# A change to a kernel

A Trainium2 kernel in raw Bass. Each change is traced through the code before it is run; then its result is given, and at the end why.

## The inputs

From the reference program:

~~~python
D_MODEL = 1024
BATCH = 1
SEQ = 256
DEPTH = 1
HEAD_DIM = 64
MOBA_HEADS = 4
MOBA_BLOCK = 256
MOBA_TOPK = 3
MOBA_Q_CHUNK = 32
FOX_HEADS = 4
ATTN_Q_BLOCK = 128
CONV_CH = 256
CONV_K = 31
MLA_HEADS = 4
MLA_Q_LORA = 256
MLA_KV_LORA = 128
MLA_NOPE = 64
MLA_ROPE = 32
MLA_V = 64
ROPE_THETA = 10000.0
BRANCH_W = 256
N_BRANCH = 4
N_GROUPS = 4
EXPERTS_PER_GROUP = 8
N_EXPERTS = N_GROUPS * EXPERTS_PER_GROUP
TOPK_IN_GROUP = 2
EXPERT_FF = 256
MOE_ROW_BLOCK = 128
NORM_EPS = 1e-6
NEG_INF = -1e30
MOBA_W = MOBA_HEADS * HEAD_DIM
FOX_W = FOX_HEADS * HEAD_DIM
IN_COLS = 3 * MOBA_W + 3 * FOX_W + FOX_HEADS + 2 * CONV_CH + MLA_Q_LORA + MLA_KV_LORA + MLA_ROPE
kernel_name = "hybrid_moba_fox_conv_mla_hmoe"
_drawn_inputs = setup_inputs
def setup_inputs(seed: int = 0) -> dict:
    key = jax.random.key(seed)
    ks = jax.random.split(key, 26)
    f32 = jnp.float32
    nrm = lambda k, shape, sc: jax.random.normal(k, shape, f32) * sc
    L = DEPTH
    return {
        "x": nrm(ks[0], (BATCH, SEQ, D_MODEL), 1.0),
        "norm1_g": 1.0 + nrm(ks[1], (L, D_MODEL), 0.02),
        "w_in": nrm(ks[2], (L, D_MODEL, IN_COLS), D_MODEL ** -0.5),
        "b_forget": 4.0 + nrm(ks[3], (L, FOX_HEADS), 0.5),
        "conv_w": nrm(ks[4], (L, CONV_K, CONV_CH), CONV_K ** -0.5),
        "conv_b": nrm(ks[5], (L, CONV_CH), 0.02),
        "conv_ln_g": 1.0 + nrm(ks[6], (L, CONV_CH), 0.02),
        "conv_ln_b": nrm(ks[7], (L, CONV_CH), 0.02),
        "mla_gq": 1.0 + nrm(ks[8], (L, MLA_Q_LORA), 0.02),
        "mla_wuq": nrm(ks[9], (L, MLA_Q_LORA, MLA_HEADS * (MLA_NOPE + MLA_ROPE)), MLA_Q_LORA ** -0.5),
        "mla_gkv": 1.0 + nrm(ks[10], (L, MLA_KV_LORA), 0.02),
        "mla_wukv": nrm(ks[11], (L, MLA_KV_LORA, MLA_HEADS * (MLA_NOPE + MLA_V)), MLA_KV_LORA ** -0.5),
        "w_gate": nrm(ks[12], (L, N_BRANCH, D_MODEL, D_MODEL), D_MODEL ** -0.5),
        "b_gate": nrm(ks[13], (L, N_BRANCH, D_MODEL), 0.02),
        "w_branch": nrm(ks[14], (L, N_BRANCH, BRANCH_W, D_MODEL), BRANCH_W ** -0.5),
        "w_out": nrm(ks[15], (L, D_MODEL, D_MODEL), D_MODEL ** -0.5),
        "norm2_g": 1.0 + nrm(ks[16], (L, D_MODEL), 0.02),
        "w_router_group": nrm(ks[17], (L, D_MODEL, N_GROUPS), D_MODEL ** -0.5),
        "b_router_group": nrm(ks[18], (L, N_GROUPS), 0.01),
        "w_router_expert": nrm(ks[19], (L, D_MODEL, N_EXPERTS), D_MODEL ** -0.5),
        "b_router_expert": nrm(ks[20], (L, N_EXPERTS), 0.01),
        "w_exp_gate": nrm(ks[21], (L, N_EXPERTS, D_MODEL, EXPERT_FF), D_MODEL ** -0.5),
        "w_exp_up": nrm(ks[22], (L, N_EXPERTS, D_MODEL, EXPERT_FF), D_MODEL ** -0.5),
        "w_exp_down": nrm(ks[23], (L, N_EXPERTS, EXPERT_FF, D_MODEL), EXPERT_FF ** -0.5),
        "final_g": 1.0 + nrm(ks[24], (D_MODEL,), 0.02),
    }
def setup_inputs(seed=0):
    import zlib
    import numpy as np
    out = dict(_drawn_inputs(seed))
    spreads = {}
    factors = {'conv_ln_b': 15.98,
     'mla_gq': 3.167,
     'mla_gkv': 4.641,
     'b_gate': 3.142,
     'b_router_group': 14.304,
     'b_router_expert': 27.202,
     'final_g': 23.252,
     'b_forget': 24.696,
     'conv_b': 5.073,
     'conv_ln_g': 8.0,
     'norm2_g': 4.47}
    for name, (base, spread) in spreads.items():
        noise = np.random.default_rng([zlib.crc32(name.encode()), seed]).standard_normal(out[name].shape)
        drawn = base * np.exp(spread * noise) if base else spread * noise
        out[name] = __import__('jax').numpy.asarray(drawn.astype(out[name].dtype))
    for name, factor in factors.items():
        out[name] = (out[name] * factor).astype(out[name].dtype)
    return out
~~~

## The kernel

This version passes the check below. Parts that the changes do not touch are left out, as marked.

~~~python
from contextlib import ExitStack
import numpy as np
import concourse.bass as bass
from concourse import mybir
F32 = mybir.dt.float32
F32R = mybir.dt.float32r
I32 = mybir.dt.int32
ALU = mybir.AluOpType
ACT = mybir.ActivationFunctionType
AXX = mybir.AxisListType.X
P = 128
D = 1024
T = 256
TT = T // P
KD = D // P
# ... lines 16 to 26 left out
STATIC = 8
WIDE = 16
CAP_WIDE, CAP_NARROW = 64, 32
STEPS = 6
GROUPS = 2 * STEPS
RING = 18
# ... lines 33 to 36 left out
SLOT = 2 * D
# ... lines 38 to 40 left out
PARTW = 4 * 260
NPART = 4
W_IN_UNITS = [("cq", 2052, 2308), ("ckv", 2308, 2468), ("fox_v", 1280, 1540), ("fox_q", 768, 1024),
# ... lines 44 to 46 left out
NIN = len(W_IN_UNITS)
# ... lines 48 to 52 left out
APART_AT = NIN + 14
# ... lines 54 to 64 left out
for _n, _c in (("ident", P), ("tri", 256), ("iota", STEP_SLOTS), ("down", EG),
# ... lines 66 to 70 left out
def shape_tables():
# ... lines 72 to 90 left out
    put("down", np.arange(EG) - 100)
    return t
def after(engine, semaphore, value):
    if not isinstance(value, int) or value > 0:
        engine.wait_ge(semaphore, value)
def trunk_kernel(nc, A, out):
    ctx = ExitStack()
    with ctx:
# ... lines 99 to 103 left out
        def alias(name, of, at, n, dt):
            return nc.alloc_sbuf_tensor_at(name, [P, n], dt, offset=placed[of] + 4 * at)[:, :]
        names = """params_in ident_in tables_in norm_in norm2_in wmla_in bias_in router_in final_in
# ... lines 107 to 116 left out
            rank_ps total_ps counts_sb sel_ready gather_ps xe_ready order_ready over_ready
            wselt_ps selt_sb hid_ps hid_t hid_ready hidt_ps hidt_sb y_ps y_hi y_split o_ps o_free
# ... lines 119 to 124 left out
        exp_in = [ctx.enter_context(nc.semaphore(f"exp_in{i}")) for i in range(RING)]
        EX = sb("expert_slots", [P, 12 * SLOT])
        mixer_area = 6 * SLOT
        def ex(slot):
            return EX[:, slot * SLOT:(slot + 1) * SLOT]
        def area(at, n):
            return EX[:, mixer_area + at:mixer_area + at + n]
# ... lines 132 to 146 left out
        SELT = sb("select_t", [P, 2, T], F32R)
# ... lines 148 to 151 left out
        def carver(area_ap, size):
            used = [0]
            def carve(n, start=None):
                if start is not None:
# ... lines 156 to 184 left out
        UPAD = mx(2 * 286).rearrange("p (j t) -> p j t", j=2)
# ... lines 186 to 204 left out
        HTTV = mo(512)
        HTT = HTTV.rearrange("p (a j c) -> p a j c", a=2, j=2)
        RANK = mo(TT * NE).rearrange("p (t e) -> p t e", t=TT)
        WT = mo(TT * NE).rearrange("p (t e) -> p t e", t=TT)
        last_at = SCR_N - 4 * SLOT
        assert mo.used() <= last_at
        def last(i, n=1):
            return SCR[:, last_at + i * SLOT:last_at + (i + n) * SLOT]
        YOUT = last(1).rearrange("p (t d) -> p t d", t=TT)
        FG = last(2)[:, 0:D]
# ... lines 215 to 226 stand in the diff
        RB_O32 = 20 + 9 * 2 + 2 * 8 + 8 * 16 + 64
        RB = ro(320)
        ORD = ro(1300)
        vv = carver(VEC[:, :], 258)
        PAR = vv(NROWS)
# ... lines 232 to 249 left out
        gap = NPART * PARTW - SLOT - 2 * D
        LIST = alias("expert_list", "w_parts", NPART * PARTW + 2 * D, gap, I32)
        dd = carver(alias("destinations", "w_parts", 2 * D, gap, F32), gap)
# ... lines 253 to 255 left out
        AT = dd(4 * STEPS).rearrange("p (n c t) -> p n c t", c=2, t=TT)
        def par(name, i=0):
            c = ROWS[name] + i
            return PAR[:, c:c + 1]
        bank = [ctx.enter_context(nc.psum_tensor(f"bank{i}", [P, 512], F32)) for i in range(8)]
# ... lines 261 to 266 stand in the diff
        w_out_v = A["w_out"][0].rearrange("(m p) n -> p m n", p=P)
        e_gate = A["w_exp_gate"][0].rearrange("e (p k) f -> e p (k f)", k=KD)
        e_up = A["w_exp_up"][0].rearrange("e (p k) f -> e p (k f)", k=KD)
        e_down = A["w_exp_down"][0].rearrange("e (p j) d -> e p (j d)", j=2)
        def unit_dma(n):
            raw = RAW[n % NRAW]
            if n < NIN:
                _, a, b = W_IN_UNITS[n]
# ... lines 275 to 289 left out
        def part(w, q, cols=slice(0, 1024)):
            at = (q % NPART) * PARTW
            return w[:, at + cols.start:at + cols.stop]
        def part_copies(q):
            n, h = divmod(q, 2)
# ... lines 295 to 308 left out
        def part_slice(w, q, where):
            a, b, k = where
            if k is None:
                return part(w, q, slice(a, b))
            return part(w, q).rearrange("p (k n) -> p k n", k=k)[:, :, a:b]
        def tiles(n, pair):
            if n < 4:
                return [(4 * n + 2 * pair + e, CAP_WIDE * e, CAP_WIDE) for e in range(2)]
            return [(WIDE + 8 * (n - 4) + 4 * pair + e, CAP_NARROW * e, CAP_NARROW) for e in range(4)]
# ... lines 318 to 330 stand in the diff
        PAIRS = [(3, 0), (3, 1), (1, 0), (1, 1), (0, 0), (0, 1)]
        block = ctx.enter_context(nc.Block())
        def f32(ap):
            return ap.bitcast(F32)
        def stripes(ap):
# ... lines 336 to 339 left out
        def _(sp):
            for t in range(TT):
                sp.dma_start(H[:, t, :], x_v[:, t, :]).then_inc(x_tile_in[t], 16)
            def load_unit(n):
                if n >= NRAW:
                    sp.wait_ge(s.w_lo, 2 * (n - NRAW) + 2)
                dst, src = unit_dma(n)
                sp.dma_start(dst, src).then_inc(raw_in[n % NRAW], 16)
            def load_branch(g):
                if g >= NRAW:
                    sp.wait_ge(s.branch_ps, g - NRAW + 1)
                dst, src = branch_dma(g)
                sp.dma_start(dst, src).then_inc(branch_in[g % NRAW], 16)
            def load_expert(i, expert):
                sp.dma_start(ring_slot(i % RING), (e_gate, e_up, e_down)[LOADS[i][1]][expert]).then_inc(exp_in[i % RING], 16)
            def rows(name):
                return ROWP[ROWS[name]:ROWS[name] + {"conv_w": 62, "b_gate": 32, "gkv": 1}.get(name, 2), :]
            for n in range(UNITS):
# ... lines 358 to 378 left out
                    sp.dma_start(BR[:, 0:4], A["b_router_group"][0].partition_broadcast(P)).then_inc(s.bias_in, 16)
                    sp.dma_start(BR[:, 4:36], A["b_router_expert"][0].partition_broadcast(P)).then_inc(s.bias_in, 16)
                if PREFETCH_AT <= n < PREFETCH_AT + 6:
                    load_expert(n - PREFETCH_AT, LOADS[n - PREFETCH_AT][0])
                if n == APART_AT:
# ... lines 384 to 400 stand in the diff
                if kind < 2:
                    sp.wait_ge(s.hid_ps, g + 1)
                else:
                    sp.wait_ge(s.y_ps, 2 * g + 2)
            for i in range(RING, LOAD_OF[STATIC, 0]):
                freed(i)
                load_expert(i, LOADS[i][0])
# ... lines 408 to 416 stand in the diff
                freed(i)
                load_expert(i, expert[position])
            count = sp.value_load(LIST[0:1, NE:NE + 1], min_val=0, max_val=MAX_OVER)
            with sp.If(count > 0):
                with sp.Fori(0, count) as j:
                    sp.wait_ge(s.hid_ps, j * 2 + GROUPS)
                    sp.wait_ge(s.y_ps, j * 4 + 2 * GROUPS)
                    for u in range(2):
                        e = sp.value_load(LIST[0:1, bass.ds(j * 2 + (NE + 1 + u), 1)], min_val=0, max_val=NE - 1)
                        for kind, slot in ((0, 2 * u), (1, 2 * u + 1), (2, 4 + u)):
                            sp.dma_start(ring_slot(slot), (e_gate, e_up, e_down)[kind][e]).then_inc(exp_in[slot], 16)
            sp.end_ifs()
            sp.wait_ge(s.hid_ps, GROUPS)
# ... lines 430 to 435 left out
        def _(pool):
# ... lines 437 to 439 left out
                nc.gpsimd.memset(KB[b], 0.0).then_inc(s.zeros_ready, 1)
            nc.gpsimd.memset(KPE, 0.0).then_inc(s.zeros_ready, 1)
            nc.gpsimd.memset(UPAD[:, :, 0:30], 0.0).then_inc(s.zeros_ready, 1)
            pool.wait_ge(s.wmla_in, 96)
            wq = WUQ[:, :, 256:384].rearrange("p j (h c) -> p j h c", h=HEADS)
# ... lines 445 to 450 stand in the diff
            act.dma_start(G1, A["norm1_g"][0].rearrange("(p k) -> p k", k=KD)).then_inc(s.norm_in, 16)
            def root(dst, total, count):
                return nc.scalar.activation(dst, total, ACT.Sqrt, bias=EPSV, scale=1.0 / count)
            def warm_roots():
# ... lines 455 to 462 left out
            def split_hi(q):
                n = q // 2
                act.wait_ge(raw_in[n % NRAW], raw_count(n))
                if q >= NPART:
                    act.wait_ge(s.part_done, q - NPART + 1)
                    act.wait_ge(s.w_lo, q - NPART + 1)
                for where, raw in part_copies(q):
                    ins = nc.scalar.activation(part_slice(WH, q, where), raw, ACT.Copy)
                ins.then_inc(s.w_hi, 1)
            split_hi(0)
            act.wait_ge(s.norm_in, 16)
            for b in range(4):
                act.wait_ge(s.xt_ps, b + 1)
                for k in (2 * b, 2 * b + 1):
                    nc.scalar.activation(XH[:, k * T:(k + 1) * T], bank[4 + b][:, (k % 2) * T:(k % 2 + 1) * T], ACT.Copy,
# ... lines 478 to 499 left out
            def projection(n):
                kind = W_IN_UNITS[n][0]
                pb = (PA, PB)[n % 2]
                b = 1 if kind.startswith("fox") else 0
                act.wait_ge(s.part_done, 2 * n + 2)
                if kind.endswith("q"):
# ... lines 506 to 511 left out
                    ins.then_inc(s.proj_evac, 1)
            def merged_hi(m):
                act.wait_ge(s.merged, NGATE - 8 + m // 2 + 1)
                for i in (m, m + 1):
                    nc.scalar.activation(MH[:, i * T:(i + 1) * T], M[:, i * T:(i + 1) * T], ACT.Copy, scale=0.5)\
# ... lines 517 to 524 stand in the diff
                        act.wait_ge(s.tmp_mul, g)
                    i, u = BRANCHES[g // 4], g % 4
                    for m in range(2):
# ... lines 528 to 533 stand in the diff
                    nc.scalar.activation(TMPA, PA[:, :], ACT.Square).then_inc(s.cq_sq, 1)
                if n == 2:
                    act.wait_ge(s.part_done, 4)
                    nc.scalar.activation(CKV, PB[:, 0:T], ACT.Copy).then_inc(s.ckv_sb, 1)
                    nc.scalar.activation(TMPB[:, 0:T], PB[:, 0:T], ACT.Square).then_inc(s.ckv_sq, 1)
# ... lines 539 to 564 left out
                split_hi(2 * n + 3)
# ... lines 566 to 578 left out
            for q in range(2 * (NIN + NGATE) + 4, 2 * UNITS):
                split_hi(q)
# ... lines 581 to 596 left out
            act.wait_ge(s.router_exp, 3)
            nc.scalar.activation(RB[:, 18:20], RB[:, 16:18], ACT.Exp).then_inc(s.router_exp, 1)
            def step(n):
                for pair in range(2):
                    after(act, s.hid_ps, n * 2 + pair + 1)
# ... lines 602 to 608 stand in the diff
                        after(act, s.selt_sb, n * 2 + pair + 1)
                        nc.scalar.activation(y_part(WH, pair, half), bank[2 + half][:, :], ACT.Copy,
                                             scale=WS[:, pair:pair + 1]).then_inc(s.y_hi, 1)
            for n in range(STEPS):
                step(n)
            act.wait_ge(s.over_ready, 1)
            count = act.value_load(LIST[0:1, NE:NE + 1], min_val=0, max_val=MAX_OVER)
            with act.If(count > 0):
                with act.Fori(0, count) as j:
                    step(j + STEPS)
            act.end_ifs()
            act.wait_ge(s.warm, 2)
            warm_roots()
            for t in range(TT):
                act.wait_ge(s.o_free, count * 4 + (4 * STEPS + 2 * t))
# ... lines 624 to 628 left out
        def _(dve):
# ... lines 630 to 639 left out
            def split_lo(q):
                dve.wait_ge(s.w_hi, q + 1)
                for where, raw in part_copies(q):
                    ins = V.tensor_tensor(part_slice(WL, q, where), raw, f32(part_slice(WH, q, where)), ALU.subtract)
                ins.then_inc(s.w_lo, 1)
            split_lo(0)
            for k in range(KD):
                dve.wait_ge(s.x_hi, 2 * (k // 2) + 2)
                V.scalar_tensor_tensor(XL[:, k * T:(k + 1) * T], bank[4 + k // 2][:, (k % 2) * T:(k % 2 + 1) * T],
# ... lines 649 to 651 left out
            def conv_steps(count):
                for _ in range(count):
                    k, j = divmod(steps[0], 2)
# ... lines 655 to 659 left out
                    src = UPAD[:, j, k:k + T]
                    if k == 0:
                        ins = V.tensor_scalar(CACC[:, j, :], src, w, None, ALU.mult)
                    else:
                        ins = V.scalar_tensor_tensor(CACC[:, j, :], src, w, CACC[:, j, :], ALU.mult, ALU.add)
                    ins.then_inc(s.conv_acc, 1)
                    steps[0] += 1
            def logits(p):
# ... lines 668 to 674 left out
                for qt in range(2):
                    for h in range(2):
# ... lines 677 to 684 left out
                        elif b == 1:
# ... lines 686 to 718 left out
                    V.tensor_tensor(mc, mc, TMPA, ALU.add).then_inc(s.merged, 1)
            def merged_lo(m):
                for i in (m, m + 1):
                    dve.wait_ge(s.merge_hi, i + 1)
                    V.scalar_tensor_tensor(ML[:, i * T:(i + 1) * T], M[:, i * T:(i + 1) * T], 0.5,
# ... lines 724 to 732 stand in the diff
                    dve.wait_ge(s.params_sb, 1)
                    V.tensor_scalar(HPAR, PAR[:, ROWS["ln_g"]:ROWS["ln_g"] + 4], 0.5, None, ALU.mult).then_inc(s.half_params, 1)
                    V.tensor_scalar(HGB, PAR[:, ROWS["b_gate"]:ROWS["b_gate"] + 32], 0.5, None, ALU.mult).then_inc(s.half_params, 1)
                if n == 3:
                    dve.wait_ge(s.part_done, 6)
# ... lines 738 to 799 left out
                split_lo(2 * n + 3)
# ... lines 801 to 826 left out
            for q in range(2 * (NIN + NGATE) + 4, 2 * UNITS):
                split_lo(q)
            for t in range(TT):
                dve.wait_ge(s.tile_done, t + 1)
                for half in range(2):
                    c = slice(half * 512, half * 512 + 512)
                    V.tensor_tensor(H[:, t, c], H[:, t, c], OUT[2 * t + half][:, :], ALU.add).then_inc(s.h_ready, 1)
# ... lines 834 to 860 left out
            GMAX, PG, GI, I1, I2, M1, M2, W1, W2 = (one() for _ in range(9))
            GC, OG = grp(), grp()
            EIN, EIN2, E1, E2, OE1, OE2, O8, W8 = (exl() for _ in range(8))
# ... lines 864 to 868 left out
            def below(n):
                return tab("down")[:, 0:n]
# ... lines 871 to 935 left out
            KEY, POS, BASE, CAPS, CNT, NUN, UBASE = (ov(NE) for _ in range(7))
# ... lines 937 to 951 left out
            def expert_order():
                olink(V.scalar_tensor_tensor(KEY, index, -1.0 / 64, CNT, ALU.mult, ALU.add))
                olink(V.tensor_scalar(KEY[:, 0:STATIC], below(STATIC), -1000.0, -92000.0, ALU.mult, ALU.add))
# ... lines 955 to 965 left out
            def destinations():
                olink(V.tensor_scalar(BASE, POS, float(WIDE), None, ALU.min))
                olink(V.tensor_tensor(BASE, BASE, POS, ALU.add))
                olink(V.tensor_scalar(BASE, BASE, float(CAP_NARROW), -1.0, ALU.mult, ALU.add))
                olink(V.tensor_scalar(CAPS, POS, float(WIDE), float(CAP_WIDE - CAP_NARROW), ALU.is_lt, ALU.mult))
                olink(V.tensor_scalar(CAPS, CAPS, float(CAP_NARROW), None, ALU.add))
                olink(V.tensor_tensor(DT, RANK, tokens(CAPS), ALU.is_gt))
                olink(V.scalar_tensor_tensor(DT2, DT, FAR, RANK, ALU.mult, ALU.add))
                olink(V.tensor_tensor(DT2, DT2, tokens(BASE), ALU.add))
                choice_sum(DEST, DT2)
                for n in range(2, STEPS):
                    olink(V.tensor_scalar(AT[:, n], DEST, -1.0 * STEP_SLOTS * n, None, ALU.add))
            def overflow_list():
# ... lines 979 to 1001 left out
                V.tensor_copy(LIST[0:1, NE:NE + 1 + MAX_UNITS], LF[0:1, NE:NE + 1 + MAX_UNITS]).then_inc(s.over_ready, 1)
            def quad(n):
                after(dve, s.wselt_ps, n * 2)
                after(dve, s.gather_ps, n * 4)
# ... lines 1006 to 1010 left out
            def weigh_quad(n):
                after(dve, s.sel_chain, n * 2 + 2)
# ... lines 1013 to 1017 left out
            def place(n, part, place):
                after(dve, s.wselt_ps, n * 2)
                after(dve, s.gather_ps, n * 4)
                slot = tab("iota")[:, 0:STEP_SLOTS]
                for t in range(TT):
# ... lines 1023 to 1025 left out
                    if t:
                        after(dve, s.wsel_ready, n * 2 + 1)
                    V.tensor_scalar(WSEL2, slot, place(1, t), WGT[:, 1, t:t + 1], ALU.is_equal, ALU.mult).then_inc(s.wsel_part, 1)
                    after(dve, s.sel_part, part * 2 + t + 1)
                    V.scalar_tensor_tensor(SEL[:, t, :], slot, place(1, t), f32(SEL[:, t, :]), ALU.is_equal, ALU.add)\
# ... lines 1031 to 1037 stand in the diff
                                    ALU.mult).then_inc(s.xe_ready, 1)
            def y_low(n, pair, half):
                after(dve, s.y_hi, n * 4 + 2 * pair + half + 1)
                V.scalar_tensor_tensor(y_part(WL, pair, half), bank[2 + half][:, :],
                                       WS[:, pair:pair + 1], f32(y_part(WH, pair, half)),
                                       ALU.mult, ALU.subtract).then_inc(s.y_split, 1)
            def hidden(n, pair):
                hb = bank[pair]
                after(dve, s.hid_t, n * 2 + pair + 1)
                V.scalar_tensor_tensor(TH[:, pair, :], TH[:, pair, :], 1.0, hb[:, 0:FF], ALU.add, ALU.mult)\
                    .then_inc(s.step_chain, 1)
                after(dve, s.step_chain, n * 2 + pair + 1)
                V.scalar_tensor_tensor(TH[:, pair, :], TH[:, pair, :], 0.5, hb[:, FF:2 * FF], ALU.mult, ALU.mult)\
# ... lines 1051 to 1057 stand in the diff
                after(dve, s.slot_weight, n * 2 + pair + 1)
                V.tensor_scalar(SELT[:, pair, :], bank[7][:, 0:T], 0.0, None, ALU.is_gt).then_inc(s.selt_sb, 1)
            def add_outputs(n):
                for t in range(TT):
                    for half in range(2):
                        c = slice(half * 512, half * 512 + 512)
                        after(dve, s.o_ps, n * 4 + 2 * t + half + 1)
                        V.tensor_tensor(H[:, t, c], H[:, t, c], bank[4 + half][:, :], ALU.add).then_inc(s.o_free, 1)
            def step(n, select_next=None, add_previous=True):
# ... lines 1067 to 1090 stand in the diff
                weigh_quad(n)
            def select_sorted(n):
                place(n, n - 2, lambda c, t: AT[:, n, c, t:t + 1])
            quad(0)
            counts()
            router_weights()
            weigh_quad(0)
            for b in range(4):
# ... lines 1099 to 1106 stand in the diff
            add_outputs(STEPS - 1)
            dve.wait_ge(s.over_ready, 1)
            count = dve.value_load(LIST[0:1, NE:NE + 1], min_val=0, max_val=MAX_OVER)
            with dve.If(count > 0):
                with dve.Fori(0, count) as j:
                    place(j + STEPS, j + (STEPS - 2), lambda c, t: OVER[:, c, t:t + 1])
                    after(dve, s.sel_chain, j * 2 + (2 * STEPS + 2))
                    after(dve, s.wsel_ready, j * 2 + (2 * STEPS + 2))
# ... lines 1115 to 1121 stand in the diff
            dve.wait_ge(s.o_free, count * 4 + (4 * STEPS + 2))
            dve.wait_ge(s.final_in, 16)
            for t in range(TT):
                dve.wait_ge(s.final_root, t + 1)
                link(V.reciprocal(RS[:, t:t + 1], RS[:, t:t + 1]))
# ... lines 1127 to 1129 left out
        def _(pe):
            mm = nc.tensor.matmul
            def transpose(dst, src):
                k = src.shape[0]
                return nc.tensor.transpose(dst, src, ident[0:k, 0:k])
            pe.wait_ge(s.ident_in, 16)
            xs = M[:, :].rearrange("p (t q k) -> p t q k", t=TT, k=KD)
            for t in range(TT):
                pe.wait_ge(s.xscaled, t + 1)
                for k in range(KD):
                    ins = transpose(bank[4 + k // 2][:, (k % 2) * T + t * P:(k % 2) * T + (t + 1) * P], xs[:, t, :, k])
                    if t == TT - 1 and k % 2:
                        ins.then_inc(s.xt_ps, 1)
            def three(dst, wh, wl, xh, xl, first, last):
                mm(dst, wh, xh, start=first, stop=False)
                mm(dst, wl, xh, start=False, stop=False)
                return mm(dst, wh, xl, start=False, stop=last)
# ... lines 1147 to 1171 left out
            def channel_sum(dst, tiles, done):
                for j, tile in enumerate(tiles):
                    ins = mm(dst, ones_mat, tile, start=(j == 0), stop=(j == len(tiles) - 1))
# ... lines 1175 to 1224 left out
            for n in range(NIN + NGATE):
# ... lines 1226 to 1288 left out
                elif n == 9:
# ... lines 1290 to 1292 left out
                else:
# ... lines 1294 to 1296 left out
                    elif n == 4:
                        pe.wait_ge(s.fox_f, 1)
                    elif n == 5:
                        pe.wait_ge(s.proj_evac, 1)
                    elif n == 6:
                        pe.wait_ge(s.proj_evac, 2)
                    elif n == 7:
                        pe.wait_ge(s.conv_a_sb, 1)
                    elif n == 8:
                        pe.wait_ge(s.conv_t, 1)
                    elif n == NIN:
                        pe.wait_ge(s.proj_evac, 4)
                    elif n == NIN + 1:
                        pe.wait_ge(s.proj_evac, 5)
                    elif n > NIN + 1:
# ... lines 1312 to 1334 left out
            for m in range(KD):
# ... lines 1336 to 1338 left out
                for t in range(TT):
                    a = slice(m * T + t * P, m * T + (t + 1) * P)
                    xh, xl = MH[:, a], ML[:, a]
                    for half in range(2):
                        c = slice(half * 512, half * 512 + 512)
                        dst = OUT[2 * t + half][:, :]
# ... lines 1345 to 1349 left out
                    elif t == TT - 1:
# ... lines 1351 to 1368 left out
            mm(PB[:, 0:NE], tri0, o32[:, 0, :], start=True, stop=True)
            mm(PB[:, NE:2 * NE], ones_mat, o32[:, 0, :], start=True, stop=False)
            mm(PB[:, NE:2 * NE], tri0, o32[:, 1, :], start=False, stop=True).then_inc(s.rank_ps, 1)
            mm(S0[:, 0:NE], ones_mat, o32[:, 0, :], start=True, stop=False)
            mm(S0[:, 0:NE], ones_mat, o32[:, 1, :], start=False, stop=True).then_inc(s.total_ps, 1)
# ... lines 1374 to 1384 stand in the diff
                        sel = SEL[:, t, :]
                        mm(dst, xh4[:, t, k, :], sel, start=(t == 0), stop=False)
                        ins = mm(dst, xl4[:, t, k, :], sel, start=False, stop=(t == TT - 1))
                ins.then_inc(s.gather_ps, 1)
            def select_t(n, pair):
                if pair == 0:
                    after(pe, s.wsel_ready, n * 2 + 2)
                    after(pe, s.hidt_sb, n * 2)
                else:
                    after(pe, s.selt_sb, n * 2 + 1)
                for t in range(TT):
                    ins = transpose(bank[7][:, t * P:(t + 1) * P], WSEL[:, t, pair * P:(pair + 1) * P])
                ins.then_inc(s.wselt_ps, 1)
# ... lines 1398 to 1418 stand in the diff
                    pe.wait_ge(exp_in[slot], j * 16 + 16 * (ring_loads(slot) + 1))
                for k in range(KD):
                    if pair == 0 and k % 2 == 0:
                        pe.wait_ge(s.xe_ready, n * 8 + k + 2)
                    ins = mm(bank[pair][:, :], xe[:, k, pair * P:(pair + 1) * P], wide(pair, k),
                             start=(k == 0), stop=(k == KD - 1))
# ... lines 1425 to 1437 stand in the diff
                    after(pe, s.hidt_sb, n * 2 + pair + 1)
                    for position, _, _ in tiles(n, pair):
                        arrived(position, 2)
                after(pe, s.y_split, n * 4 + (half + 1 if pair else half - 1))
                for j in range(2):
                    for position, at, width in tiles(n, pair):
                        w = ring_slot(LOAD_OF[position, 2] % RING)[:, j * D + half * 512:j * D + half * 512 + 512]
                        ins = mm(bank[2 + half][at:at + width, :], HTT[:, pair, j, at:at + width], w,
                                 start=(j == 0), stop=(j == 1), skip_group_check=True)
                ins.then_inc(s.y_ps, 1)
            def over_down(n, pair, half, j):
                if half == 0:
                    pe.wait_ge(s.hidt_sb, n * 2 + pair + 1)
                    pe.wait_ge(exp_in[4 + pair], j * 16 + 16 * (ring_loads(4 + pair) + 1))
                pe.wait_ge(s.y_split, n * 4 + (half + 1 if pair else half - 1))
                for f in range(2):
                    ins = mm(bank[2 + half][:, :], HTT[:, pair, f, :],
                             ring_slot(4 + pair)[:, f * D + half * 512:f * D + half * 512 + 512],
                             start=(f == 0), stop=(f == 1))
                ins.then_inc(s.y_ps, 1)
            def scatter(n):
                for t in range(TT):
                    for half in range(2):
                        i = 2 * t + half
                        after(pe, s.o_free, n * 4 + i + 1)
                        for pair in range(2):
                            after(pe, s.y_split, n * 4 + 2 * pair + half + 1)
                            lhs = SELT[:, pair, t * P:(t + 1) * P]
                            mm(bank[4 + half][:, :], lhs, y_part(WH, pair, half), start=(pair == 0), stop=False)
# ... lines 1467 to 1496 stand in the diff
            scatter(STEPS - 1)
            count = pe.value_load(LIST[0:1, NE:NE + 1], min_val=0, max_val=MAX_OVER)
            with pe.If(count > 0):
                with pe.Fori(0, count) as j:
# ... lines 1501 to 1513 stand in the diff
        "mla_wukv", "w_gate", "b_gate", "w_branch", "w_out", "norm2_g", "w_router_group", "b_router_group",
        "w_router_expert", "b_router_expert", "w_exp_gate", "w_exp_up", "w_exp_down", "final_g"]
def kernel(**inputs):
    import concourse.bacc as bacc
# ... lines 1518 to 1520 left out
    for name in _INS:
        a = np.ascontiguousarray(inputs[name])
        arrays[f"in_{name}"] = a
        aps[name] = nc.dram_tensor(f"in_{name}", a.shape, mybir.dt.from_np(a.dtype), kind="ExternalInput").ap()
    arrays["in_tables"] = shape_tables()
    aps["tables"] = nc.dram_tensor("in_tables", (P, NTAB), F32, kind="ExternalInput").ap()
    out = nc.dram_tensor("out_y", (1, T, D), F32, kind="ExternalOutput").ap()
# ... lines 1528 to 1530 left out
~~~

## The check

Each version is built for the chip and then run in the instruction-level simulator with its race detector on. The run must end, and the outputs must be finite and agree with the reference within bounds. A version can fail by a data race, a semaphore race, a deadlock, NaN or inf, wrong values, a read of memory that it has not written, or a refusal by the build. The simulator fills memory that was never written with NaN and refuses most reads of bytes that still belong to an earlier tile. The race detector takes semaphore waits and drains, with what follows from them, as order. Queue order serves between TensorE's matmuls and transposes, except in the row-tile case below; on another engine it does not order a compute instruction's write after an earlier compute instruction's read, whatever the distance. It also counts as data races, when nothing orders them, two engines on one PSUM bank and 32-partition quadrant, reads included; two matmuls from different row tiles of one tiling mode into one bank and quadrant; and two Pool instructions in which different Q7 cores both read or both write the same 16 partitions, the cores being counted from each operand's start partition. A wait on an engine's compute instruction covers its earlier compute instructions. Most reads of SBUF or PSUM bytes last written under another tensor's name are refused, padding included.

## Change 1, to the kernel above

~~~diff
--- before.py
+++ after.py
@@ -215,12 +215,12 @@
         tails = alias("part_words", "w_parts", 0, 2 * NPART * PARTW, F32).rearrange("p (a n) -> p a n", a=2)[:, :, NPART * PARTW - SLOT:]
         def both(ap):
             return ap.rearrange("p (a n) -> p a n", a=2)
-        WIDE_PAIRS = {0: both(EX[:, 0:2 * SLOT]), 1: both(EX[:, 2 * SLOT:4 * SLOT]), 3: both(last(1, 2)),
-                      4: both(EX[:, 6 * SLOT:8 * SLOT]), 6: both(EX[:, 10 * SLOT:12 * SLOT]), 7: tails}
-        DOWN_PAIRS = {2: (ex(4), ex(5)), 5: (last(3), ex(8)), 8: (ex(9), last(0))}
+        RING_PAIRS = [both(EX[:, 0:2 * SLOT]), both(EX[:, 2 * SLOT:4 * SLOT]), both(EX[:, 4 * SLOT:6 * SLOT]),
+                      both(last(2, 2)), both(EX[:, 6 * SLOT:8 * SLOT]), both(EX[:, 8 * SLOT:10 * SLOT]),
+                      both(EX[:, 10 * SLOT:12 * SLOT]), tails, both(last(0, 2))]
+        LATE = 2 * 8
         def ring_slot(r):
-            pair, i = divmod(r, 2)
-            return WIDE_PAIRS[pair][:, i, :] if pair in WIDE_PAIRS else DOWN_PAIRS[pair][i]
+            return RING_PAIRS[r // 2][:, r % 2, :]
         ro = carver(last(0), SLOT)
         WR = ro(KD * 36).rearrange("p (k n) -> p k n", k=KD)
         LG = ro(72).rearrange("p (t n) -> p t n", t=TT)
@@ -261,6 +261,7 @@
         PA, PB, BRB, S0, S1, PT, PV, MISC = bank
         OUT = (S0, S1, PT, PV)
         HT = (PA, PB, BRB, MISC)
+        GATHER = (bank[6], bank[4], bank[5], bank[6])
         x_v = A["x"][0].rearrange("(t p) d -> p t d", p=P)
         out_v = out[0].rearrange("(t p) d -> p t d", p=P)
         w_in_v = A["w_in"][0].rearrange("(p k) n -> p k n", k=KD)
@@ -318,13 +319,14 @@
         LOADS = []
         for g in range(GROUPS):
             at = [position for position, _, _ in tiles(g // 2, g % 2)]
-            for i in range(0, len(at), 2):
-                LOADS += [(at[i], 0, g), (at[i], 1, g), (at[i + 1], 0, g), (at[i + 1], 1, g), (at[i], 2, g), (at[i + 1], 2, g)]
+            for position in at:
+                LOADS += [(position, 0, g), (position, 1, g)]
+            LOADS += [(position, 2, g) for position in at]
         LOAD_OF = {(position, kind): i for i, (position, kind, _) in enumerate(LOADS)}
         def ring_loads(r):
             return len(range(r, len(LOADS), RING))
         def wide(pair, k):
-            return WIDE_PAIRS[pair].rearrange("p a (k f) -> p a k f", k=KD)[:, :, k, :]
+            return RING_PAIRS[pair].rearrange("p a (k f) -> p a k f", k=KD)[:, :, k, :]
         def y_part(w, pair, half):
             at = pair * D + half * 512
             return w[:, at:at + 512]
@@ -384,17 +386,17 @@
                     sp.wait_ge(s.attn_ready, len(PAIRS))
                     sp.wait_ge(s.conv_out, 2)
                 if APART_AT <= n < APART_AT + 3:
-                    i = (6, 7, 10)[n - APART_AT]
+                    i = (6, 7, LATE + 1)[n - APART_AT]
                     load_expert(i, LOADS[i][0])
             sp.wait_ge(s.branch_ps, NGATE)
             sp.wait_ge(s.merged, NGATE - 4)
             sp.dma_start(WR[:, :, 0:NG], A["w_router_group"][0].rearrange("(p k) n -> p k n", k=KD)).then_inc(s.router_in, 16)
             sp.dma_start(WR[:, :, NG:36], A["w_router_expert"][0].rearrange("(p k) n -> p k n", k=KD)).then_inc(s.router_in, 16)
             sp.wait_ge(s.w_lo, 2 * UNITS)
-            for i in (8, 9, 11):
+            for i in (8, 9, 10):
                 load_expert(i, LOADS[i][0])
             sp.wait_ge(s.tile_done, TT)
-            for i in (12, 13, 14, 15, 16):
+            for i in (11, 12, 13, 14, 15):
                 load_expert(i, LOADS[i][0])
             def freed(i):
                 _, kind, g = LOADS[i - RING]
@@ -408,9 +410,6 @@
             sp.wait_ge(s.order_ready, 1)
             expert = {}
             for i in range(LOAD_OF[STATIC, 0], len(LOADS)):
-                if i == LOAD_OF[STATIC, 0] + 6:
-                    sp.wait_ge(s.over_ready, 1)
-                    load_expert(RING - 1, LOADS[RING - 1][0])
                 position, kind, _ = LOADS[i]
                 if kind == 0:
                     expert[position] = sp.value_load(LIST[0:1, position:position + 1], min_val=0, max_val=NE - 1)
@@ -445,6 +444,9 @@
             for j in range(2):
                 nc.gpsimd.tensor_copy(WROT[:, j, :, 0:16], wq[:, j, :, 16:32]).then_inc(s.wrot_ready, 1)
                 nc.gpsimd.tensor_copy(WROT[:, j, :, 16:32], wq[:, j, :, 0:16]).then_inc(s.wrot_ready, 1)
+            pool.wait_ge(s.over_ready, 1)
+            position, kind, _ = LOADS[LATE]
+            pool.dma_start(ring_slot(LATE), (e_gate, e_up, e_down)[kind][position]).then_inc(exp_in[LATE], 16)
         @block.scalar
         def _(act):
             act.dma_start(ident, A["tables"][:, 0:P]).then_inc(s.ident_in, 16)
@@ -517,8 +519,9 @@
                         .then_inc(s.merge_hi, 1)
             split_hi(1)
             for n in range(NIN + NGATE + 1):
-                split_hi(2 * n + 2)
                 g = n - 1 - NIN
+                if g < 0:
+                    split_hi(2 * n + 2)
                 if g >= 0:
                     act.wait_ge(s.part_done, 2 * (NIN + g) + 2)
                     if g >= 1:
@@ -528,6 +531,7 @@
                         c = i * 8 + u * 2 + m
                         nc.scalar.activation(TMPB[:, m * T:(m + 1) * T], (PA, PB)[g % 2][:, m * T:(m + 1) * T], ACT.Tanh,
                                              bias=HGB[:, c:c + 1], scale=0.5).then_inc(s.gate_t, 1)
+                    split_hi(2 * n + 2)
                 if n == 1:
                     act.wait_ge(s.part_done, 2)
                     nc.scalar.activation(flat(CQ), PA[:, :], ACT.Copy).then_inc(s.cq_sb, 1)
@@ -602,7 +606,6 @@
                     after(act, s.hid_ready, n * 2 + pair)
                     nc.scalar.activation(TH[:, pair, :], bank[0 + pair][:, 0:FF], ACT.Tanh, scale=0.5)\
                         .then_inc(s.hid_t, 1)
-                for pair in range(2):
                     for half in range(2):
                         after(act, s.y_ps, n * 4 + 2 * pair + half + 1)
                         after(act, s.o_ps, n * 4)
@@ -724,9 +727,9 @@
                                            f32(MH[:, i * T:(i + 1) * T]), ALU.mult, ALU.subtract).then_inc(s.merge_split, 1)
             split_lo(1)
             for n in range(NIN + NGATE + 1):
-                split_lo(2 * n + 2)
                 if n - 1 - NIN >= 0:
                     merge(n - 1 - NIN)
+                split_lo(2 * n + 2)
                 if n == 2:
                     dve.wait_ge(s.params_ps, 1)
                     V.tensor_copy(PAR, MISC[:, 0:NROWS]).then_inc(s.params_sb, 1)
@@ -1031,7 +1034,7 @@
                         .then_inc(s.sel_chain, 1)
                     after(dve, s.wsel_part, part * 4 + 2 * t + 2)
                     V.tensor_tensor(WSEL[:, t, :], WSEL[:, t, :], WSEL2, ALU.add).then_inc(s.wsel_ready, 1)
-            def take_gathered(n, b, src=bank[6]):
+            def take_gathered(n, b, src):
                 after(dve, s.gather_ps, n * 4 + b + 1)
                 for k in (2 * b, 2 * b + 1):
                     V.tensor_scalar(M[:, k * T:(k + 1) * T], src[:, (k % 2) * T:(k % 2 + 1) * T], G2[:, k:k + 1], None,
@@ -1051,7 +1054,8 @@
                     .then_inc(s.hid_ready, 1)
             def hidden_t(n, pair):
                 after(dve, s.hidt_ps, n * 2 + pair + 1)
-                V.tensor_copy(HTT[:, pair, :, :], bank[7][:, T:2 * T].rearrange("p (j c) -> p j c", j=2)).then_inc(s.hidt_sb, 1)
+                V.tensor_copy(HTT[:, pair, :, :], bank[6 + pair][:, T:2 * T].rearrange("p (j c) -> p j c", j=2))\
+                    .then_inc(s.hidt_sb, 1)
             def slot_weights(n, pair):
                 after(dve, s.wselt_ps, n * 2 + pair + 1)
                 V.reduce_max(WS[:, pair:pair + 1], bank[7][:, 0:T], AXX).then_inc(s.slot_weight, 1)
@@ -1067,24 +1071,23 @@
                 hidden(n, 0)
                 if add_previous:
                     add_outputs(n - 1)
+                hidden_t(n, 0)
                 slot_weights(n, 0)
                 slot_weights(n, 1)
+                y_low(n, 0, 0)
+                y_low(n, 0, 1)
                 if select_next is not None:
                     select_next()
-                hidden_t(n, 0)
                 hidden(n, 1)
                 if select_next is not None:
-                    take_gathered(n + 1, 0)
+                    take_gathered(n + 1, 0, GATHER[0])
                 hidden_t(n, 1)
                 if select_next is not None:
-                    take_gathered(n + 1, 1)
-                y_low(n, 0, 0)
+                    take_gathered(n + 1, 1, GATHER[1])
+                    take_gathered(n + 1, 2, GATHER[2])
+                y_low(n, 1, 0)
                 if select_next is not None:
-                    take_gathered(n + 1, 2)
-                y_low(n, 0, 1)
-                if select_next is not None:
-                    take_gathered(n + 1, 3)
-                y_low(n, 1, 0)
+                    take_gathered(n + 1, 3, GATHER[3])
                 y_low(n, 1, 1)
             def select_quad(n):
                 quad(n)
@@ -1099,8 +1102,10 @@
                 take_gathered(0, b, bank[4 + b])
             dve.drain().then_inc(s.o_free, 2)
             expert_order()
-            step(0, lambda: select_quad(1), add_previous=False)
-            destinations()
+            def select_last_static():
+                select_quad(1)
+                destinations()
+            step(0, select_last_static, add_previous=False)
             overflow_list()
             for n in range(1, STEPS):
                 step(n, (lambda: select_sorted(n + 1)) if n + 1 < STEPS else None)
@@ -1115,7 +1120,7 @@
                     V.tensor_scalar(OVER, OVER, -1.0 * STEP_SLOTS, None, ALU.add).then_inc(s.over_moved, 1)
                     after(dve, s.over_moved, j + 1)
                     for b in range(4):
-                        take_gathered(j + STEPS, b)
+                        take_gathered(j + STEPS, b, GATHER[b])
                     step(j + STEPS, add_previous=False)
                     add_outputs(j + STEPS)
             dve.end_ifs()
@@ -1374,11 +1379,17 @@
             xe = M[:, :].rearrange("p (k c) -> p k c", k=KD)
             xh4 = XH[:, :].rearrange("p (t k q) -> p t k q", t=TT, k=KD)
             xl4 = XL[:, :].rearrange("p (t k q) -> p t k q", t=TT, k=KD)
-            def gather_part(n, b, into=bank[6], first=False):
+            def gather_part(n, b, into=None):
                 if b == 0:
                     after(pe, s.sel_chain, n * 2 + 2)
-                if not first:
-                    after(pe, s.xe_ready, n * 8 + 2 * b)
+                if into is None:
+                    into = GATHER[b]
+                    if b == 0:
+                        pe.wait_ge(s.hidt_sb, n * 2 - 1)
+                    elif b == 3:
+                        pe.wait_ge(s.xe_ready, n * 8 + 2)
+                    else:
+                        pe.wait_ge(s.o_free, n * 4 + 2)
                 for k in (2 * b, 2 * b + 1):
                     dst = into[:, (k % 2) * T:(k % 2 + 1) * T]
                     for t in range(TT):
@@ -1398,21 +1409,19 @@
             def arrived(position, kind):
                 i = LOAD_OF[position, kind]
                 pe.wait_ge(exp_in[i % RING], 16 * (i // RING + 1))
-            def hidden(n, pair, ks=range(KD)):
-                if ks[0] == 0:
-                    after(pe, s.hid_ready, n * 2 - 1 + pair)
-                    for position, _, _ in tiles(n, pair):
-                        arrived(position, 0)
-                        arrived(position, 1)
-                for k in ks:
+            def hidden(n, pair):
+                after(pe, s.hid_ready, n * 2 - 1 + pair)
+                for position, _, _ in tiles(n, pair):
+                    arrived(position, 0)
+                    arrived(position, 1)
+                for k in range(KD):
                     if pair == 0 and k % 2 == 0:
                         pe.wait_ge(s.xe_ready, n * 8 + k + 2)
                     for position, at, width in tiles(n, pair):
                         x = xe[:, k, pair * P + at:pair * P + at + width]
                         ins = mm(bank[pair][at:at + width, :], x, wide(LOAD_OF[position, 0] % RING // 2, k),
                                  start=(k == 0), stop=(k == KD - 1), skip_group_check=True)
-                if ks[-1] == KD - 1:
-                    ins.then_inc(s.hid_ps, 1)
+                ins.then_inc(s.hid_ps, 1)
             def over_hidden(n, pair, j):
                 pe.wait_ge(s.hid_ready, n * 2 - 1 + pair)
                 for slot in (2 * pair, 2 * pair + 1):
@@ -1425,13 +1434,11 @@
                 ins.then_inc(s.hid_ps, 1)
             def hidden_t(n, pair):
                 after(pe, s.hid_ready, n * 2 + pair + 1)
-                if pair == 0:
+                if pair:
                     after(pe, s.selt_sb, n * 2 + 2)
-                else:
-                    after(pe, s.hidt_sb, n * 2 + 1)
                 h2 = TH[:, pair, :].rearrange("p (f j) -> p f j", j=2)
                 for j in range(2):
-                    ins = transpose(bank[7][:, T + j * P:T + (j + 1) * P], h2[:, :, j])
+                    ins = transpose(bank[6 + pair][:, T + j * P:T + (j + 1) * P], h2[:, :, j])
                 ins.then_inc(s.hidt_ps, 1)
             def down(n, pair, half):
                 if half == 0:
@@ -1467,30 +1474,29 @@
                             ins = mm(bank[4 + half][:, :], lhs, y_part(WL, pair, half), start=False, stop=(pair == 1))
                         ins.then_inc(s.o_ps, 1)
             def step(n):
+                more = n + 1 < STEPS
                 hidden(n, 0)
                 if n:
                     scatter(n - 1)
+                hidden_t(n, 0)
                 select_t(n, 0)
-                hidden(n, 1, range(0, KD // 2))
+                down(n, 0, 0)
                 select_t(n, 1)
-                hidden(n, 1, range(KD // 2, KD))
-                hidden_t(n, 0)
-                if n + 1 < STEPS:
+                down(n, 0, 1)
+                hidden(n, 1)
+                if more:
                     gather_part(n + 1, 0)
-                down(n, 0, 0)
+                    gather_part(n + 1, 1)
                 hidden_t(n, 1)
-                if n + 1 < STEPS:
-                    gather_part(n + 1, 1)
-                down(n, 0, 1)
-                if n + 1 < STEPS:
+                if more:
                     gather_part(n + 1, 2)
                 down(n, 1, 0)
-                if n + 1 < STEPS:
+                if more:
                     gather_part(n + 1, 3)
                 down(n, 1, 1)
             pe.wait_ge(s.hs_split, TT)
             for b in range(4):
-                gather_part(0, b, bank[4 + b], first=True)
+                gather_part(0, b, bank[4 + b])
             pe.wait_ge(s.counts_sb, 1)
             for n in range(STEPS):
                 step(n)
@@ -1501,13 +1507,16 @@
                     n = j + STEPS
                     for b in range(4):
                         gather_part(n, b)
-                    for pair in range(2):
-                        over_hidden(n, pair, j)
-                        select_t(n, pair)
-                    for pair in range(2):
-                        hidden_t(n, pair)
-                        for half in range(2):
-                            over_down(n, pair, half, j)
+                    over_hidden(n, 0, j)
+                    hidden_t(n, 0)
+                    select_t(n, 0)
+                    over_down(n, 0, 0, j)
+                    select_t(n, 1)
+                    over_down(n, 0, 1, j)
+                    over_hidden(n, 1, j)
+                    hidden_t(n, 1)
+                    over_down(n, 1, 0, j)
+                    over_down(n, 1, 1, j)
                     scatter(n)
             pe.end_ifs()
 _INS = ["x", "norm1_g", "w_in", "b_forget", "conv_w", "conv_b", "conv_ln_g", "conv_ln_b", "mla_gq", "mla_wuq", "mla_gkv",
~~~

### Trace

1. Hunks in order.
 - Ring slots become nine uniform pairs; `LATE` = 16; slots 16 and 17 are `last(0)`, `last(1)`.
 - `GATHER` = banks 6, 4, 5, 6.
 - `LOADS` puts a group's wide weights before its down weights; `wide` indexes `RING_PAIRS`.
 - SP load numbers change; the late load leaves SP.
 - Pool gains that load, behind `over_ready`, on `exp_in[16]`.
 - ACT and DVE move `split_hi`/`split_lo` behind the gate work.
 - ACT's step does hid_t then y_hi per pair.
 - `take_gathered` takes `src`; `hidden_t` uses bank 6 + pair.
 - DVE's step is reordered; `destinations` moves into step 0; the overflow loop passes `GATHER[b]`.
 - PE: `gather_part` has new waits, `hidden` loses its split, and step and overflow loop are reordered.

2. Ring places. The EX loads 0..5 keep slots 0..5. At `APART_AT` loads 6, 7, 17 go to `last(2)`, `last(3)`, `last(1)`; before, 6, 7, 10 went to `last(1)`, `last(2)`, `last(3)`, so the same three areas are filled behind the same waits. Loads 8, 9, 10 take EX 6, 7, 8, as 8, 9, 11 did. Loads 11..15 take EX 9, 10, 11 and the tails, as 12..16 did. No area is filled earlier than its old gate.

3. Late load. `LOADS[16]` is in group 2 (loads 12..17): (4,0),(4,1),(5,0),(5,1),(4,2),(5,2), so index 16 is (4, 2). Its slot is `last(0)`, which holds the router scratch `RB` and `ORD`. Could the DMA overwrite scratch still in use? `pool.wait_ge(s.over_ready, 1)` follows the last write of the overflow list, and `destinations` precedes it on DVE. A plain fp32 copy from the GpSimd queue is legal. The next load of slot 16 is 34, freed by `y_ps` >= 6, which stands behind `arrived(4, 2)`.

4. Load cycles. Group 8 is loads 48..59: wides in slots 12..17, 0, 1, downs in 2..5. Every wide start is even, so `% RING // 2` names a whole pair. Load 68 (group 9, down) replaces 50 (group 8, wide), which needs `hid_ps` >= 9. Load 95 replaces 77 (group 10). Each freed group is earlier than the loaded one, so SP closes no cycle. For the tail, slot 6 (`FG`) last holds load 78 and slot 17 (`YOUT`) load 89, both wides covered by `hid_ps` >= 12. Overflow slots 0..5 have six ring loads each, matching `ring_loads`.

5. Gate reorder. In trip n the tanh waits `part_done` >= 2n. Parts up to 2n + 1 were split in trip n - 1, so PE can produce that. `split_hi(2n+2)` itself waits `part_done` >= 2n - 1. The inner lines of `merge` are left out; parts 2n and 2n + 1 are split before it in any case.

6. PE step 0 up to the gathers. `gather_part(0, b, bank[4 + b])` passes `into`, so the new waits are skipped. DVE's four takes give `xe_ready` = 8, and `dve.drain().then_inc(s.o_free, 2)` gives `o_free` = 2. `hidden(0, 0)` waits `xe_ready` 2, 4, 6, 8, which also frees banks 4..7. `hidden_t(0, 0)` waits `hid_ready` 1 and writes bank 6; DVE copies it, `hidt_sb` = 1. `select_t(0, 0)` writes bank 7, `slot_weights` reads it, `selt_sb` = 1, then `select_t(0, 1)`. `down(0, 0, *)` writes banks 2 and 3; ACT and DVE read them in turn. `hidden(0, 1)` waits `hid_ready` >= 0, skipped. None of these closes a cycle.

7. Gathers of group 1 in PE step 0. The call is `gather_part(n + 1, 0)`, so n = 1 inside. b = 0 waits `sel_chain` >= 4, from `select_quad(1)`, and `pe.wait_ge(s.hidt_sb, n * 2 - 1)` = 1, which is met.
 Next `gather_part(1, 1)` takes the `else` branch: `pe.wait_ge(s.o_free, n * 4 + 2)` = 6. Who raises `o_free` to 6?

8. The increments of `o_free` printed are the drain's 2 and one per addition in `add_outputs`, four per step. DVE's step 0 is called with `add_previous=False`, so no addition runs there. `add_outputs(0)` runs in DVE step 1 after `hidden(1, 0)`, and waits `o_ps` >= 1..4. `o_ps` is raised by `scatter(0)`, which PE issues in `step(1)`, behind the waiting gather on the same in-order queue. DVE also cannot leave step 0: `hidden_t(0, 1)` waits `hidt_ps` >= 2, and PE issues that transpose after `gather_part(1, 1)`.

9. Could a left-out line give `o_free` another 4? The closing wait of the passing code is `count * 4 + (4 * STEPS + 2)` = 26 with no overflow: 2 from the drain plus 24 from six steps. `scatter(0)` waits 1, 2, 3, 4, which protects banks 4 and 5 only if the start is 2. The total is consistent with no other increment. So `o_free` stands at 2 while PE asks for 6.

10. The same expression in the overflow loop: n = 6 + j asks 26 + 4j, reached after the previous `add_outputs`, since there the preceding scatter is already issued. In the static steps the gather for step N comes before `scatter(N - 1)`, so 4N + 2 counts additions that are not yet possible. At N = 1 it stops at once.

11. Remaining places. b = 3 waits `xe_ready` >= 10, raised by `take_gathered(1, 0)`; that is reachable in itself. Bank 6's second use and bank 7's shared halves are ordered by `hidt_sb`, `selt_sb` and `xe_ready`. `take_gathered(n + 1, 0)` rewrites `M` behind `gather_ps`, whose producer follows `hidden(n, 1)` on TensorE; the Trainium skill's TensorE page says matmuls start and complete in program order, so the old reads are over.

12. Weighing. No printed access before the stop is unordered, and no new operand is illegal. PE's wait for `o_free` = 6 in step 0 needs additions that need PE's own later scatter; it holds on every schedule. DVE then waits on `hidt_ps` and the rest follow. The forecast is a hang in the first expert step.

Verdict before the run: it deadlocks (chance of passing: 3 in 100).

### Result

The version deadlocked.

~~~text
DeadlockException: Deadlock detected!
simulate(): machine quiescent with 33 timeline(s) still parked — deadlock:
  core 0 I-1247: parked on SemWait { wait: SyncWait { sync_type: semaphore, id: 204, ant_name: Some("y_ps"), wait_mode: sem_ge_imm, wait_value: Some(3), wait_reg: None }, receive_overhead_ns: 4 }
  core 0 I-2198: parked on SemWait { wait: SyncWait { sync_type: semaphore, id: 202, ant_name: Some("hidt_ps"), wait_mode: sem_ge_imm, wait_value: Some(2), wait_reg: None }, receive_overhead_ns: 7 }
  core 0 I-237: parked on SemWait { wait: SyncWait { sync_type: semaphore, id: 204, ant_name: Some("y_ps"), wait_mode: sem_ge_imm, wait_value: Some(4), wait_reg: None }, receive_overhead_ns: 0 }
[cut]
~~~

## Trying a fix

Steps 7 to 9 found this fault: PE stands at `o_free` >= 6 in `gather_part(1, 1)` with 2 given. Hence `hidt_ps` >= 2 (DVE) and `y_ps` >= 3 and 4 (ACT and SP) never arrive; the cut list shows no PE line.

~~~diff
--- before.py
+++ after.py
@@ -1390,5 +1390,5 @@
                         pe.wait_ge(s.xe_ready, n * 8 + 2)
                     else:
-                        pe.wait_ge(s.o_free, n * 4 + 2)
+                        pe.wait_ge(s.o_free, n * 4 + (-2 if isinstance(n, int) else 2))
                 for k in (2 * b, 2 * b + 1):
                     dst = into[:, (k % 2) * T:(k % 2 + 1) * T]
~~~

A static gather for group N follows `scatter(N - 2)`, so banks 4 and 5 are free at 2 + 4(N - 1) = 4N - 2 increments: 2 at N = 1. The overflow gather follows `scatter(N - 1)` and keeps 4N + 2. Earlier takes are covered by `xe_ready` in `hidden`. The later printed waits balance by count. What remains is a race in left-out lines or around the late Pool load, hidden so far; a pass is likely. Chance of passing: 85 in 100.

The patched version stopped with an error in the simulator.

~~~text
RuntimeError: Attempt to update semaphore #248 exp_in16 but it's being used by a software dma
~~~

### A second try, on top of the first

The first fault is gone: the deadlock list no longer appears, and the run now stops at one it likely hid. `exp_in16` is `exp_in[LATE]`. The new Pool block starts `LOADS[16]` from the GpSimd queue, a software DMA, with `.then_inc(exp_in[LATE], 16)`. SP's `load_expert` then raises `exp_in[i % RING]` for loads 34, 52, 70 and 88, which all fall on slot 16, from a hardware queue; the simulator refuses that update. In the passing kernel SP issued every expert load. A repair has to keep the two kinds of DMA on separate semaphores. Moving the load back to SP would undo the change's purpose, so the Pool load gets `late_in`. `arrived` must wait on it for load 16 and count one load fewer for the later loads of slot 16.

~~~diff
--- before.py
+++ after.py
@@ -124,4 +124,5 @@
         x_tile_in = [ctx.enter_context(nc.semaphore(f"x_tile_in{i}")) for i in range(TT)]
         exp_in = [ctx.enter_context(nc.semaphore(f"exp_in{i}")) for i in range(RING)]
+        late_in = ctx.enter_context(nc.semaphore("late_in"))
         EX = sb("expert_slots", [P, 12 * SLOT])
         mixer_area = 6 * SLOT
@@ -447,5 +448,5 @@
             pool.wait_ge(s.over_ready, 1)
             position, kind, _ = LOADS[LATE]
-            pool.dma_start(ring_slot(LATE), (e_gate, e_up, e_down)[kind][position]).then_inc(exp_in[LATE], 16)
+            pool.dma_start(ring_slot(LATE), (e_gate, e_up, e_down)[kind][position]).then_inc(late_in, 16)
         @block.scalar
         def _(act):
@@ -1409,5 +1410,8 @@
             def arrived(position, kind):
                 i = LOAD_OF[position, kind]
-                pe.wait_ge(exp_in[i % RING], 16 * (i // RING + 1))
+                if i == LATE:
+                    pe.wait_ge(late_in, 16)
+                else:
+                    pe.wait_ge(exp_in[i % RING], 16 * (i // RING + (i % RING != LATE)))
             def hidden(n, pair):
                 after(pe, s.hid_ready, n * 2 - 1 + pair)
~~~

`late_in` is raised only by Pool and `exp_in[16]` only by SP. Load 34 brings 16 and its wait asks 16, load 88 brings 64 and asks 64; other slots keep their counts, and the overflow loop uses slots 0 to 5. SP still refills slot 16 behind `y_ps` >= 6. The new semaphore needs a free number: the message shows 248 for `exp_in16`, so it likely fits below 256. A race in later steps may still show. Chance of passing: 84 in 100.

The patched version passed the check.

The pass bears out both patches together: the `o_free` count and the separate `late_in`. It does not test either alone, and the patched version was not run on a chip. Both faults are cured: 4N - 2 counts exactly the increments of `o_free` that precede a static gather, and Pool keeps its load. No overlap is given up; one more semaphore is used. The printed code shows no other place to mend.

## Why change 1 failed

The first rule comes from the code: a `wait_ge` on an in-order queue must not need an increment that depends on a later instruction of that queue. Before the change the gathers for step 0 used banks 4 to 7 and, with `first=True`, had no bank wait; every other gather used bank 6 and waited on `xe_ready`, which DVE raises without any later scatter.

The second rule comes from the run: a semaphore may not be raised by a DMA of a hardware queue while, as the message puts it, it is being used by a software DMA. Before the change the load into that ring slot was SP's as well, so the count of 16 per load had one kind of source. The Trainium skill's DMA page makes the split: DMAs issued from GpSimd are software-generated, those from SP and ACT hardware-generated. It also advises one dedicated semaphore for a DMA.

A chip would hang on the first fault too (not run): the Trainium skill's page on debugging hangs names unsatisfiable semaphore waits as a cause. For the second, the run shows only the simulator's refusal.

The trace in hindsight. The forecast was right. Step 8 decided it, on step 7's value. The recount agrees: 2 from the drain, 24 additions in six steps, 26 in the closing wait; group 8 is loads 48 to 59, and load 16 is (4, 2).

The result confirms step 8's DVE wait on `hidt_ps` 2. Step 9 had to infer from totals that no left-out line raises `o_free`; the pass with 4N - 2 agrees with that. Step 5 rested partly on unprinted lines of `merge`; the patches leave that order alone, and the patched version passed.

The trace missed the second fault. Step 1 noted the load on `exp_in[16]`, and step 3 found the copy legal on the GpSimd queue and named load 34 as the next in the slot, but neither asked whether a software DMA and SP's hardware DMAs may share the semaphore. The deadlock hid it: load 34 stands behind `y_ps` >= 6, which the first step could not reach. The forecast for the first patch missed it too, naming only a race as the remaining risk.

To carry over. When a gather for step n + 1 is issued inside step n with a count-based wait, recompute the count with the inner n, and check that no counted increment depends on an instruction issued later on the waiting queue, beginning with the first step. When a DMA moves between SP or ACT and GpSimd, list every other DMA that raises its semaphore, and give the moved one its own if the kinds differ, correcting the counts of the waits that follow.
